# A change to a kernel

A Trainium2 kernel in raw Bass. Each change is traced through the code before it is run; then its result is given, and at the end why.

## The inputs

From the reference program:

~~~python
D_MODEL = 1024
BATCH = 1
SEQ = 512
DEPTH = 2
N_MIXERS = 4
DN_ALPHA = (2.0 * DEPTH) ** 0.25
DN_BETA = (8.0 * DEPTH) ** -0.25
LN_EPS = 1e-5
GDN_HEADS = 8
GDN_DK = D_MODEL // GDN_HEADS
GDN_DV = D_MODEL // GDN_HEADS
GDN_CONV = 4
GDN_CHUNK = 64
RET_HEADS = 4
RET_DK = D_MODEL // RET_HEADS
RET_DV = 2 * D_MODEL // RET_HEADS
RET_CHUNK = 128
RET_ROPE_BASE = 10000.0
GMLP_CHUNK = 128
GMLP_WIDTH = 2 * D_MODEL
GMLP_GROUPS = 8
SB_HEADS = 16
SB_DH = D_MODEL // SB_HEADS
SB_BLOCK = 128
FFN_HIDDEN = ((8 * D_MODEL // 3 + 255) // 256) * 256
FFN_CONV = 3
F32 = jnp.float32
DEPTH_2 = 1
HG_HEADS = 4
HG_HD = 128
HG_WIDTH = HG_HEADS * HG_HD
HG_CHUNK = 64
NSA_HEADS = 8
NSA_KV_HEADS = 2
NSA_HD = 64
NSA_GROUP = NSA_HEADS // NSA_KV_HEADS
NSA_WIDTH = NSA_HEADS * NSA_HD
NSA_KV_WIDTH = NSA_KV_HEADS * NSA_HD
N_BRANCH = 3
CMP_BLOCK = 32
CMP_STRIDE = 16
CMP_HIDDEN = 256
SLC_BLOCK = 64
SLC_TOPK = 16
SLC_Q_CHUNK = 64
WIN = 512
WIN_Q_BLOCK = 128
ROPE_DIM = NSA_HD // 4
def setup_inputs(seed=0):
    out = dict(first_inputs(seed))
    for name, value in second_inputs(seed + 1).items():
        if name != "x":
            out[name + "_2"] = value
    return out
def setup_inputs(seed=0):
    import zlib
    import numpy as np
    out = dict(_drawn_inputs(seed))
    spreads = {}
    factors = {'cond_b': 8.0,
     'ada_b': 4.429,
     'ffn_conv_b': 8.0,
     'gdn_norm_w': 8.0,
     'norm1_g_2': 6.833,
     'hg_norm_g_2': 22.073,
     'q_norm_g_2': 93.804,
     'k_norm_g_2': 30.593,
     'pe_cmp_2': 200.0,
     'norm2_g_2': 20.198,
     'conv_b_2': 20.775}
    for name, (base, spread) in spreads.items():
        noise = np.random.default_rng([zlib.crc32(name.encode()), seed]).standard_normal(out[name].shape)
        drawn = base * np.exp(spread * noise) if base else spread * noise
        out[name] = __import__('jax').numpy.asarray(drawn.astype(out[name].dtype))
    for name, factor in factors.items():
        out[name] = (out[name] * factor).astype(out[name].dtype)
    return out
~~~

## The kernel

This version passes the check below. Parts that the changes do not touch are left out, as marked.

~~~python
from contextlib import ExitStack
import numpy as np
import concourse.bass as bass
from concourse import mybir
ACT = mybir.ActivationFunctionType
ALU = mybir.AluOpType
F32 = mybir.dt.float32
I32 = mybir.dt.int32
AX = mybir.AxisListType.X
P = 128
D = 1024
T = 512
KC = D // P
NT = T // P
# ... lines 15 to 19 left out
GH = 8
RH, RDK, RDV = 4, 256, 512
# ... lines 22 to 24 left out
NCMP = (T - CB) // CS + 1
# ... lines 26 to 33 left out
    def tick(self, *name):
        self.n += 1
        if name:
            self.plan[(self.engine, *name)] = self.n
        return 1
# ... lines 39 to 68 left out
def program(nc, dr, out, plan):
    loads = load_order()
    load_at = {key: n for n, key in enumerate(loads)}
    with ExitStack() as ctx:
        def sb(name, shape, dt=F32):
            return ctx.enter_context(nc.sbuf_tensor(name, shape, dt))
        def sem(name):
            return ctx.enter_context(nc.semaphore(name))
        B = [ctx.enter_context(nc.psum_tensor(f"bank{i}", [P, 512], F32)) for i in range(8)]
        B4 = [b[:, :].rearrange("p (i c) -> p i c", c=P) for b in B]
        pe_done, act_done, dve_done, pool_done = (sem(n) for n in ("pe_done", "act_done", "dve_done", "pool_done"))
# ... lines 80 to 84 left out
        PE, AC, DV, PO = (Steps(plan, e) for e in ("pe", "act", "dve", "pool"))
        DONE = {"pe": pe_done, "act": act_done, "dve": dve_done, "pool": pool_done}
        def at(*name):
            return plan.get(name, 1)
        ring = sb("ring", [P, SLOTS, SLOT])
        XT = sb("XT", [P, KC, T])
        HT = sb("HT", [P, KC, T])
        arena = sb("arena", [P, 21504])
        ident = sb("ident", [P, P])
        maskL = sb("maskL", [P, 7, P])
        maskU = sb("maskU", [P, 7, P])
        causal = sb("causal", [P, 4, P])
        ones = sb("ones", [P, 4, P])
        sel = sb("sel", [GH, GH, P])
        mod = sb("mod", [P, 3, 48])
        mod1 = sb("mod1", [P, 3, 48])
        ada_b = sb("ada_b", [P, 3, 48])
        lnp = sb("lnp", [P, 6, KC, 2])
        ffc = sb("ffc", [P, 3, FC, 2, 4])
        gconv = sb("gconv", [P, 3 * GH, 4])
        gvec = sb("gvec", [P, 16])
        cvec = sb("cvec", [P, 3, KC])
# ... lines 107 to 112 stand in the diff
            v = arena[:, offset:offset + size]
            if len(shape) == 2:
                v = v.rearrange("p (a b) -> p a b", b=shape[1])
            if len(shape) == 3:
# ... lines 117 to 122 stand in the diff
            n = stages.index(stage) if stage in stages else (stages.append(stage) or len(stages) - 1)
            if n and eng is not None:
                for other, steps in (("pe", PE), ("act", AC), ("dve", DV), ("pool", PO)):
# ... lines 126 to 139 left out
        def pe_ada(pe, i, l):
            pe.wait_ge(dve_done, at("dve", "ada", i, l))
            for u in range(4):
                c = 64 + 48 * i + 4 * l + u
                last = nc.tensor.matmul(B[7][:, c:c + 1], ada_acc[l % 2][:, u, :], ones[:, 0, 0:1], start=True, stop=True)
            last.then_inc(pe_done, PE.tick("ada", i, l))
        def dve_ada(dve, i, l, k0=0, k1=KC):
            n = load_at[("ada", i, l)]
            e = int(i == 2)
            if k0 == 0:
                dve.wait_ge(ring_full[n % SLOTS], 16 * (n // SLOTS + 1))
                if l >= 2:
                    dve.wait_ge(pe_done, at("pe", "ada", i, l - 2))
                elif i:
                    dve.wait_ge(pe_done, at("pe", "ada", i - 1, 10 + l))
            w = ring[:, n % SLOTS, :].rearrange("p (u k n) -> p u k n", u=4, k=KC)
            acc = ada_acc[l % 2]
            for k in range(k0, k1):
                if k == 0:
                    ins = nc.vector.tensor_scalar(acc, w[:, :, 0, :], evec[:, e, 0:1], None, ALU.mult)
                else:
                    dve.wait_ge(dve_done, ada_step[0])
                    ins = nc.vector.scalar_tensor_tensor(out=acc, in0=w[:, :, k, :], scalar=evec[:, e, k:k + 1], in1=acc,
                                                         op0=ALU.mult, op1=ALU.add)
                ins.then_inc(dve_done, DV.tick("ada", i, l))
                ada_step[0] = DV.n
            if k1 == KC:
                DV.mark("used", n)
# ... lines 168 to 170 left out
        def pe_residual(pe, tag, key_of, kc, src, per_load, has_mean, has_squares=True):
# ... lines 172 to 180 left out
            for n in range(KC):
                w = units(pe, key_of(n // per_load), kc)
                bank = B[n % 2]
# ... lines 184 to 187 left out
                last.then_inc(pe_done, PE.tick(tag, "proj", n))
# ... lines 189 to 202 left out
        def pe_squares(pe, tag):
            for n in range(KC):
                pe.wait_ge(act_done, at("act", tag, "square", n))
                nc.tensor.matmul(B[3][:, :], ones[:, 1, :], squares[n % 2], start=(n == 0), stop=(n == KC - 1))\
# ... lines 207 to 210 left out
        def pe_up(pe, i):
            tag = f"up{i}"
            begin(None, None, tag)
            for j in range(FC):
# ... lines 215 to 221 left out
                        last = nc.tensor.matmul(B[2 * (j % 2) + half][:, :], w[:, 2 * (j % 2) + half, k, :], HT[:, k, :],
                                                start=(k == 0), stop=(k == KC - 1))
# ... lines 224 to 232 stand in the diff
        ffn_y = region(FC * T, 2, T)
        ffn_u = region(FC * T + 2 * T, 2, T)
        def dve_residual(dve, tag, gate, i):
            begin(dve, "dve", tag)
            g = mod1 if i < 2 else mod
            for n in range(KC):
                dve.wait_ge(pe_done, at("pe", tag, "proj", n))
                nc.vector.scalar_tensor_tensor(out=XT[:, n, :], in0=B[n % 2][:, :], scalar=g[:, i, gate + n:gate + n + 1],
                                               in1=XT[:, n, :], op0=ALU.mult, op1=ALU.add)\
                    .then_inc(dve_done, DV.tick(tag, "res", n))
            DV.mark("end", tag)
        def dve_combine(dve, which, i, sc, sh, scaled):
# ... lines 245 to 248 left out
            nc.vector.tensor_tensor(comb_v[:, 1, :], comb_v[:, 1, :], mod[:, i, sh:sh + KC], ALU.add).then_inc(dve_done, DV.tick())
            nc.vector.tensor_scalar(comb_v[:, 2, :], g, ALPHA if scaled else 1.0, None, ALU.mult).then_inc(dve_done, DV.tick())
            nc.vector.tensor_scalar(comb_v[:, 3, :], b, ALPHA if scaled else 1.0, None, ALU.mult).then_inc(dve_done, DV.tick())
        def dve_layer_norm(dve, tag, stats, which, i, sc, sh, scaled):
# ... lines 253 to 255 left out
            nc.vector.tensor_tensor(rstd, B[3][:, :], mean2, ALU.subtract).then_inc(dve_done, DV.tick())
            dve.wait_ge(dve_done, DV.n)
            nc.vector.tensor_scalar(rstd, rstd, 0.0, None, ALU.max).then_inc(dve_done, DV.tick(tag, "var"))
            for n in range(KC):
                nc.vector.tensor_tensor(XT[:, n, :], XT[:, n, :], B[2][:, :], ALU.subtract).then_inc(dve_done, DV.tick())
                if n == 3:
                    dve.wait_ge(act_done, at("act", tag, "std"))
                    nc.vector.reciprocal(rstd, rstd).then_inc(dve_done, DV.tick())
# ... lines 264 to 270 left out
        def act_layer_norm(act, tag, stats, modulate):
# ... lines 272 to 275 left out
            nc.scalar.activation(rstd, rstd, ACT.Sqrt, bias=gvec[:, 4:5]).then_inc(act_done, AC.tick(tag, "std"))
# ... lines 277 to 285 left out
        def pool_layer_norm(pool, tag):
# ... lines 287 to 290 left out
            last.then_inc(pool_done, PO.tick(tag, "affine"))
            PO.mark("end", tag)
        def act_rms(act, tag, stats):
# ... lines 294 to 301 left out
            nc.scalar.activation(rstd, B[3][:, :], ACT.Sqrt, bias=gvec[:, 5:6]).then_inc(act_done, AC.tick(tag, "std"))
# ... lines 303 to 317 left out
        def conv(dve, out_, src, taps, width):
            nc.vector.tensor_scalar(out_, src[:, :], taps(width - 1), None, ALU.mult).then_inc(dve_done, DV.tick())
            for j in range(1, width):
                dve.wait_ge(dve_done, DV.n)
                last = nc.vector.scalar_tensor_tensor(out=out_[:, j:], in0=src[:, 0:T - j], scalar=taps(width - 1 - j), in1=out_[:, j:],
                                                      op0=ALU.mult, op1=ALU.add)
                if j < width - 1:
                    last.then_inc(dve_done, DV.tick())
            return last
        def dve_up(dve, i):
            tag = f"up{i}"
            begin(dve, "dve", tag)
            for j in range(FC):
# ... lines 331 to 333 left out
                if i == 2:
                    conv(dve, ffn_u[:, s, :], B[2 * s + 1], lambda m: ffc[:, i, j, 1, m:m + 1], 3).then_inc(dve_done, DV.tick())
# ... lines 336 to 350 left out
        def act_up(act, i):
            tag = f"up{i}"
            begin(act, "act", tag)
            for j in range(FC):
                act.wait_ge(dve_done, at("dve", tag, "conv", j))
# ... lines 356 to 358 left out
        def dve_mod(dve, i, c0, c1, l):
# ... lines 360 to 363 left out
            nc.vector.tensor_scalar(mod1[:, i, c0:c1], mod[:, i, c0:c1], 1.0, None, ALU.add).then_inc(dve_done, DV.tick("mod", i, c1))
        o = 0
        OT_g = region(0, GH, T)
        o = GH * T
        G = {}
# ... lines 369 to 373 left out
        ROWS = region(o, T); o += T
        COLS = region(o, NT, P); o += T
# ... lines 376 to 382 left out
        def pe_dense4(pe, key, n0, n1):
            h = key[1]
            w = units(pe, key)
            for n in range(n0, n1):
                u, k = n // KC, n % KC
                if k == 0:
                    if u >= 2:
                        pe.wait_ge(dve_done, at("dve", "gdn", "conv", h, u - 2))
                    elif h and u == 0:
                        pe.wait_ge(dve_done, at("dve", "gdn", "conv", h - 1, 2))
# ... lines 393 to 395 left out
                if k == KC - 1:
                    last.then_inc(pe_done, PE.tick("gdn", "proj", h, u))
            if n1 == 4 * KC:
                used(key)
        def pe_gdn(pe):
# ... lines 401 to 408 left out
            for i in range(NT):
                last = nc.tensor.transpose(B4[3][:, i, :], ROWS[:, i * P:(i + 1) * P], ident[:, :])
            last.then_inc(pe_done, PE.tick("gdn", "cols"))
# ... lines 412 to 458 stand in the diff
                        last.then_inc(pe_done, PE.tick("gdn", "DT", h, l))
# ... lines 460 to 466 stand in the diff
                last.then_inc(pe_done, PE.tick("gdn", "U", h))
                for i in range(NT):
# ... lines 469 to 474 stand in the diff
                    if i:
                        pe.wait_ge(dve_done, at("dve", "gdn", "S", h, i - 1))
                        nc.tensor.matmul(B[2][:, 0:P], G["W4"][:, i, :], gdn_S[:, (i - 1) % 2, :], start=True, stop=True)\
                            .then_inc(pe_done, PE.tick("gdn", "wS", h, i))
                        nc.tensor.matmul(B4[3][:, i, :], gdn_S[:, (i - 1) % 2, :], G["qe4"][:, i, :], start=True, stop=False)
                    pe.wait_ge(dve_done, at("dve", "gdn", "vn", h, i))
                    if i < NT - 1:
                        nc.tensor.matmul(B[5][:, 0:P], G["kd4"][:, i, :], gdn_vn[:, i % 2, :], start=True, stop=True)\
                            .then_inc(pe_done, PE.tick("gdn", "kv", h, i))
                    last = nc.tensor.matmul(B4[3][:, i, :], gdn_vn[:, i % 2, :], G["QK4"][:, i, :], start=(i == 0), stop=True)
# ... lines 485 to 493 stand in the diff
            S1, S2 = G["s1"], G["s2"]
            act.wait_ge(dve_done, at("dve", "gdn", "zeros"))
            act.wait_ge(pe_done, at("pe", "gdn", "ab"))
            nc.scalar.activation(ROWS[32:32 + GH, :], B[3][32:32 + GH, :], ACT.Sigmoid).then_inc(act_done, AC.tick())
            nc.scalar.activation(S1[0:GH, :], B[3][0:GH, :], ACT.Abs, bias=gvec[0:GH, 2:3]).then_inc(act_done, AC.tick())
            nc.scalar.activation(S2[0:GH, :], B[3][0:GH, :], ACT.Relu, bias=gvec[0:GH, 2:3]).then_inc(act_done, AC.tick())
            act.wait_ge(act_done, AC.n)
            nc.scalar.activation(S1[0:GH, :], S1[0:GH, :], ACT.Exp, scale=-1.0).then_inc(act_done, AC.tick())
            nc.scalar.activation(small[0:GH, 40:41], gvec[0:GH, 1:2], ACT.Exp).then_inc(act_done, AC.tick())
            act.wait_ge(act_done, AC.n)
            nc.scalar.activation(S1[0:GH, :], S1[0:GH, :], ACT.Ln, bias=1.0).then_inc(act_done, AC.tick("gdn", "softplus"))
            act.wait_ge(dve_done, at("dve", "gdn", "gc"))
# ... lines 506 to 516 stand in the diff
                nc.scalar.activation(S1, G["qs"], ACT.Square).then_inc(act_done, AC.tick("gdn", "sq", h, 0))
# ... lines 518 to 532 stand in the diff
                nc.scalar.activation(G["U"], B[2][:, :], ACT.Copy).then_inc(act_done, AC.tick())
# ... lines 534 to 548 stand in the diff
            for l in range(4):
                dve_ada(dve, 0, l)
            dve_mod(dve, 0, 0, 16, 3)
            dve.wait_ge(dve_done, DV.n)
            for n in range(KC):
                last = nc.vector.tensor_scalar(HT[:, n, :], XT[:, n, :], mod1[:, 0, 8 + n:9 + n], mod[:, 0, n:n + 1], ALU.mult, ALU.add)
# ... lines 555 to 557 left out
            nc.vector.memset(reset[0:GH, :], 1.0).then_inc(dve_done, DV.tick())
            nc.vector.memset(ROWS, 0.0).then_inc(dve_done, DV.tick("gdn", "zeros"))
            dve.wait_ge(dve_done, DV.n)
            nc.vector.memset(reset[0:GH, 0::P], 0.0).then_inc(dve_done, DV.tick())
            dve.wait_ge(act_done, at("act", "gdn", "softplus"))
            nc.vector.tensor_scalar(small[0:GH, 41:42], small[0:GH, 40:41], -1.0, None, ALU.mult).then_inc(dve_done, DV.tick())
            nc.vector.tensor_tensor(G["s1"][0:GH, :], G["s1"][0:GH, :], G["s2"][0:GH, :], ALU.add).then_inc(dve_done, DV.tick())
            dve.wait_ge(dve_done, DV.n)
            nc.vector.tensor_scalar(G["s1"][0:GH, :], G["s1"][0:GH, :], small[0:GH, 41:42], None, ALU.mult).then_inc(dve_done, DV.tick())
            dve.wait_ge(dve_done, DV.n)
            nc.vector.tensor_tensor_scan(ROWS[0:GH, :], reset[0:GH, :], G["s1"][0:GH, :], 0.0, ALU.mult, ALU.add)\
                .then_inc(dve_done, DV.tick())
            dve.wait_ge(dve_done, DV.n)
            rows4 = ROWS[0:GH, :].rearrange("p (i c) -> p i c", c=P)
            nc.vector.tensor_tensor(G["r14"][0:GH, :, :], rows4[:, :, P - 1:P].to_broadcast([GH, NT, P]), rows4, ALU.subtract)\
                .then_inc(dve_done, DV.tick("gdn", "gc"))
            DV.mark("gdn", "rows")
            dve_conv4(dve, 0, 0)
            dve_conv4(dve, 0, 1)
            dve.wait_ge(pe_done, at("pe", "gdn", "cols"))
            nc.vector.tensor_copy(COLS[:, :, :], B4[3]).then_inc(dve_done, DV.tick())
            dve.wait_ge(pe_done, at("pe", "gdn", "eglb"))
# ... lines 580 to 616 stand in the diff
                    return mask[:, l:l + 1, :].to_broadcast([P, NT, P])
                idb = ident[:, :].rearrange("p (a c) -> p a c", a=1).to_broadcast([P, NT, P])
# ... lines 619 to 625 stand in the diff
                nc.vector.tensor_tensor(G["E4"], idb, G["E4"], ALU.subtract).then_inc(dve_done, DV.tick("gdn", "inv", h, 0))
# ... lines 627 to 645 stand in the diff
                        nc.vector.tensor_copy(gdn_vn[:, 0, :], G["U4"][:, 0, :]).then_inc(dve_done, DV.tick("gdn", "vn", h, 0))
                    else:
# ... lines 648 to 653 stand in the diff
                            nc.vector.tensor_copy(gdn_S[:, 0, :], B[5][:, 0:P]).then_inc(dve_done, DV.tick("gdn", "S", h, 0))
                        else:
                            dve.wait_ge(dve_done, at("dve", "gdn", "S", h, i - 1))
                            nc.vector.scalar_tensor_tensor(out=gdn_S[:, i % 2, :], in0=gdn_S[:, (i - 1) % 2, :], scalar=EGLB[:, h, i:i + 1],
                                                           in1=B[5][:, 0:P], op0=ALU.mult, op1=ALU.add)\
# ... lines 659 to 671 stand in the diff
            begin(pool, "pool", "gdn")
            for h in range(GH):
                pool.wait_ge(act_done, at("act", "gdn", "decay", h))
# ... lines 675 to 681 stand in the diff
        o = 16 * T
        R = {}
        for name in ("q1", "q2", "k1", "k2", "ta", "tb", "tc", "td", "sq0", "sq1", "rs"):
# ... lines 685 to 692 left out
        def pe_ret(pe):
# ... lines 694 to 707 left out
            for h in range(RH):
                X, Y = 4 * (h % 2), 4 - 4 * (h % 2)
                w = slot_of(pe, ("ret_v", h)).rearrange("p (k n) -> p k n", k=KC)
                if h:
                    pe.wait_ge(act_done, at("act", "ret", "std", h - 1))
# ... lines 713 to 717 left out
                pe.wait_ge(pool_done, at("pool", "ret", "rope", h))
# ... lines 719 to 742 left out
                for c in range(4):
                    pe.wait_ge(act_done, at("act", "ret", "sq", h, c))
# ... lines 745 to 747 left out
        def dve_ret(dve):
            begin(dve, "dve", "ret")
            dve.wait_ge(ret_tables_in, 32)
            for h in range(RH):
                X = 4 * (h % 2)
                for n, dsts in ((0, ("ta", "tb")), (2, ("tc", "td"))):
                    if h:
                        dve.wait_ge(pool_done, at("pool", "ret", "rope", h - 1))
                    if n:
                        dve.wait_ge(pool_done, at("pool", "ret", "ropeq", h))
# ... lines 758 to 830 left out
        NX = region(o, 8, T); o += 8 * T
# ... lines 832 to 988 left out
        def dve_hg(dve):
# ... lines 990 to 992 left out
            for h in range(HH):
                b, q, k = BH[:, h, :], QH[:, h, :], KH[:, h, :]
                def diff(t):
# ... lines 996 to 999 left out
                    if kind == "diag":
                        b8 = b.rearrange("p (n e) -> p n e", e=8)
                        ins = nc.vector.tensor_tensor(d.rearrange("p (n e) -> p n e", e=8), b8, b8[:, :, x:x + 1].to_broadcast([P, T // 8, 8]),
                                                      ALU.subtract)
                    elif kind == "level":
# ... lines 1005 to 1009 left out
                        ins = nc.vector.tensor_tensor(dup, up, ref, ALU.subtract)
                    elif kind == "qe":
                        ins = nc.vector.tensor_copy(d, b)
                    else:
                        b4 = tiles(b)
                        ins = nc.vector.tensor_tensor(tiles(d), b4[:, :, P - 1:P].to_broadcast([P, NT, P]), b4, ALU.subtract)
# ... lines 1016 to 1026 left out
                for t, (kind, x) in enumerate(TASKS):
# ... lines 1028 to 1031 left out
                    if kind == "diag":
# ... lines 1033 to 1036 left out
                        ins = nc.vector.scalar_tensor_tensor(out=hgb[f"P{t % 2}"], in0=d, scalar=1.0, in1=q, op0=ALU.min, op1=ALU.mult)
                    elif kind == "level":
                        if x > 3:
                            dve.wait_ge(pe_done, at("pe", "hg", "task", h, t - 1))
                        ins = nc.vector.tensor_tensor(halves(hgb["QL"], x)[1], halves(d, x)[1], halves(q, x)[1], ALU.mult)
                    elif kind == "qe":
                        ins = nc.vector.tensor_tensor(hgb["QE"], d, q, ALU.mult)
                    else:
                        ins = nc.vector.tensor_tensor(hgb[f"P{t % 2}"], d, k, ALU.mult)
# ... lines 1046 to 1054 left out
                for i in range(NT - 1):
                    dve.wait_ge(pe_done, at("pe", "hg", "kv", h, i))
                    if i == 0:
                        ins = nc.vector.tensor_copy(hgS[:, 0, :], B[5][:, 0:P])
                    else:
                        dve.wait_ge(dve_done, DV.n)
                        ins = nc.vector.scalar_tensor_tensor(out=hgS[:, i % 2, :], in0=hgS[:, (i - 1) % 2, :], scalar=small[:, 16 + i:17 + i],
# ... lines 1062 to 1071 left out
        def pool_hg(pool):
            begin(pool, "pool", "hg")
            pool.wait_ge(dve_done, at("dve", "hg", "zeros"))
            for h in range(HH):
                k = KH[:, h, :]
                for t, (kind, x) in enumerate(TASKS[:12]):
                    pool.wait_ge(dve_done, at("dve", "hg", "q", h, t))
                    if kind == "diag":
                        p8 = hgb[f"P{t % 2}"].rearrange("p (n e) -> p n e", e=8)
                        k8 = k.rearrange("p (n e) -> p n e", e=8)
                        ins = nc.gpsimd.tensor_tensor(p8, p8, k8[:, :, x:x + 1].to_broadcast([P, T // 8, 8]), ALU.mult)
                    else:
                        ins = nc.gpsimd.tensor_tensor(halves(hgb["KL"], x)[0], halves(hgb[f"D{t % 2}"], x)[0], halves(k, x)[0], ALU.mult)
# ... lines 1085 to 1116 left out
        SB = (0, 1, 6)
        NORMED = [0, 1, 2, 3, 4, 6, 7]
        GAIN = {0: 0, 1: 0, 2: 0, 3: 0, 4: 1, 6: 2, 7: 3}
        SCALE = ND ** -0.5
# ... lines 1121 to 1196 left out
        def act_nsa(act):
# ... lines 1198 to 1216 left out
            def exp(n):
# ... lines 1218 to 1221 left out
                if b == 0:
                    ins = nc.scalar.activation(tiles(Pn[n % 3])[:, :, 0:NCMP], B4[SB[n % 3]][:, :, 0:NCMP], ACT.Exp, scale=SCALE)
                else:
                    ins = nc.scalar.activation(Pn[n % 3][:, 0:(i + 1) * P], B[SB[n % 3]][:, 0:(i + 1) * P], ACT.Exp, scale=SCALE,
                                               bias=small[:, 20 + n % 3:21 + n % 3], accum_out=small[:, 40 + n % 3:41 + n % 3])
                ins.then_inc(act_done, AC.tick("nsa", "exp", n))
            exp(0)
            for n, (r, g, b, i) in enumerate(ITEMS):
# ... lines 1230 to 1234 left out
                if b == 0:
                    ins = nc.scalar.activation(PTn[n % 2][0:NCMP, :], B[2 + n % 2][0:NCMP, :], ACT.Copy)
                else:
                    ins = nc.scalar.activation(PTn[n % 2][:, 0:(i + 1) * P], B[2 + n % 2][:, 0:(i + 1) * P], ACT.Copy)
                ins.then_inc(act_done, AC.tick("nsa", "pt", n))
            AC.mark("end", "nsa")
        def dve_nsa(dve):
# ... lines 1242 to 1255 left out
            for kv in range(2):
                src = NX[:, 4 + kv, :]
                for a in range(2):
# ... lines 1259 to 1261 left out
                    ins = nc.vector.tensor_tensor(dst, tok, pos, ALU.add)
# ... lines 1263 to 1270 left out
            def front(n):
# ... lines 1272 to 1281 left out
                else:
                    S = B[SB[n % 3]]
                    mx = small[:, 28 + n % 3:29 + n % 3]
                    step(nc.vector.tensor_tensor_reduce(out=S[:, 0:(i + 1) * P], in0=S[:, 0:(i + 1) * P], in1=tri[:, (3 - i) * P:4 * P],
                                                        scale=1.0, scalar=-3e38, op0=ALU.add, op1=ALU.max, accum_out=mx))
# ... lines 1287 to 1479 left out
    last = np.arange(NCMP) * CS + CB - 1
# ... lines 1481 to 1484 left out
    inv = f(10000.0) ** (-np.linspace(0.0, 1.0, RDK // 2, dtype=f))
# ... lines 1486 to 1561 left out
    kc, vc, ks, vs, kw, vw = (w[:, 2560 + P * n:2560 + P * (n + 1)] for n in range(6))
# ... lines 1563 to 1590 left out
~~~

## The check

Each version is built for the chip and then run in the instruction-level simulator with its race detector on. The run must end, and the outputs must be finite and agree with the reference within bounds. A version can fail by a data race, a semaphore race, a deadlock, NaN or inf, wrong values, a read of memory that it has not written, or a refusal by the build. The simulator fills memory that was never written with NaN and refuses most reads of bytes that still belong to an earlier tile.

## Change 1, to the kernel above

~~~diff
--- before.py
+++ after.py
@@ -107,6 +107,7 @@
         evec = sb("evec", [P, 2, KC])
         wab = sb("wab", [P, KC, 64])
         small = sb("small", [P, 64])
+        rqk = sb("rqk", [P, 16])
         comb_v = sb("comb_v", [P, 4, KC])
         def region(offset, *shape):
             size = int(np.prod(shape))
@@ -117,6 +118,7 @@
                 v = v.rearrange("p (a b c) -> p a b c", b=shape[1], c=shape[2])
             return v
         block = ctx.enter_context(nc.Block())
+        conv_step = [0]
         ada_step = [0]
         stages = []
         def begin(eng, me, stage):
@@ -224,9 +226,10 @@
                 last.then_inc(pe_done, PE.tick(tag, "proj", j))
                 if j % 2:
                     used(("up", i, j // 2))
-                    if i < 2:
-                        pe_ada(pe, i + 1, j // 2)
+                    if i < 2 and j > 1:
+                        pe_ada(pe, i + 1, j // 2 - 1)
             if i < 2:
+                pe_ada(pe, i + 1, 10)
                 pe_ada(pe, i + 1, 11)
             PE.mark("end", tag)
         hidden = region(0, FC, T)
@@ -412,47 +415,56 @@
             for h in range(GH):
                 last = nc.tensor.matmul(B[4][:, 4 * h:4 * h + 4], sel[:, h, :], EGL[0:GH, :], start=True, stop=True)
             last.then_inc(pe_done, PE.tick("gdn", "eglb"))
+            pe.wait_ge(dve_done, at("dve", "gdn", "eglb"))
+            nc.tensor.matmul(B[4][:, :], sel[:, 0, :], ROWS[0:GH, :], start=True, stop=True).then_inc(pe_done, PE.tick("gdn", "gcb", 0))
             pe_dense4(pe, ("gdn", 0), 16, 32)
             for h in range(GH):
                 def fill(part):
                     if h + 1 < GH:
                         pe_dense4(pe, ("gdn", h + 1), 2 * part, 2 * part + 2)
-                pe.wait_ge(act_done, at("act", "gdn", "sq", h, 0))
-                nc.tensor.matmul(B[2][:, :], ones[:, 0, :], G["s1"], start=True, stop=True).then_inc(pe_done, PE.tick("gdn", "ssq", h, 0))
-                pe.wait_ge(act_done, at("act", "gdn", "sq", h, 1))
+                for m, sq in enumerate(("s14", "s24")):
+                    pe.wait_ge(act_done, at("act", "gdn", "sq", h, m))
+                    for i in range(NT):
+                        last = nc.tensor.matmul(B[2][:, 4 * m + i:4 * m + i + 1], G[sq][:, i, :], ones[:, 0, 0:1], start=True, stop=True)
+                last.then_inc(pe_done, PE.tick("gdn", "ssq", h))
+                fill(0)
                 if h:
-                    pe.wait_ge(dve_done, at("dve", "gdn", "out", h - 1))
-                nc.tensor.matmul(B[3][:, :], ones[:, 0, :], G["s2"], start=True, stop=True).then_inc(pe_done, PE.tick("gdn", "ssq", h, 1))
-                if h == 0:
-                    pe.wait_ge(dve_done, at("dve", "gdn", "eglb"))
-                nc.tensor.matmul(B[4][:, :], sel[:, h, :], ROWS[0:GH, :], start=True, stop=True).then_inc(pe_done, PE.tick("gdn", "gcb", h))
-                pe.wait_ge(act_done, at("act", "gdn", "std", h))
+                    pe.wait_ge(act_done, at("act", "gdn", "oc", h - 1))
+                pe.wait_ge(dve_done, at("dve", "gdn", "rqk", h))
+                for m, bank in ((1, 2), (0, 3)):
+                    for i in range(NT):
+                        last = nc.tensor.matmul(B4[bank][:, i, :], rqk[:, 4 * m + i:4 * m + i + 1].to_broadcast([P, P]), ident[:, :],
+                                                start=True, stop=True)
+                    last.then_inc(pe_done, PE.tick("gdn", "rb", h, m))
                 for i in range(NT):
-                    last = nc.tensor.transpose(B4[2][:, i, :], G["vs4"][:, i, :], ident[:, :])
+                    last = nc.tensor.transpose(B4[6][:, i, :], G["vs4"][:, i, :], ident[:, :])
                 last.then_inc(pe_done, PE.tick("gdn", "vtok", h))
                 pe.wait_ge(dve_done, at("dve", "gdn", "khat", h))
-                for i in range(NT):
-                    last = nc.tensor.transpose(B4[3][:, i, :], G["ks4"][:, i, :], ident[:, :])
-                last.then_inc(pe_done, PE.tick("gdn", "ktok", h))
                 for i in range(NT):
                     last = nc.tensor.matmul(B4[5][:, i, :], G["ks4"][:, i, :], G["ks4"][:, i, :], start=True, stop=True)
                 last.then_inc(pe_done, PE.tick("gdn", "kk", h))
                 for i in range(NT):
+                    last = nc.tensor.transpose(B4[2][:, i, :], G["ks4"][:, i, :], ident[:, :])
+                last.then_inc(pe_done, PE.tick("gdn", "ktok", h))
+                pe.wait_ge(dve_done, at("dve", "gdn", "qhat", h))
+                pe.wait_ge(act_done, at("act", "gdn", "vb", h))
+                for i in range(NT):
                     last = nc.tensor.matmul(B4[6][:, i, :], G["ks4"][:, i, :], G["qs4"][:, i, :], start=True, stop=True)
                 last.then_inc(pe_done, PE.tick("gdn", "qk", h))
-                fill(0)
                 pe.wait_ge(dve_done, at("dve", "gdn", "L", h))
                 for i in range(NT):
                     last = nc.tensor.transpose(B4[5][:, i, :], G["L4"][:, i, :], ident[:, :])
                 last.then_inc(pe_done, PE.tick("gdn", "LT", h))
                 fill(1)
+                fill(2)
                 for l in range(1, 7):
-                    pe.wait_ge(dve_done, at("dve", "gdn", "inv", h, l - 1))
+                    pe.wait_ge(dve_done, at("dve", "gdn", "D", h, l - 1))
                     for i in range(NT):
                         last = nc.tensor.matmul(B4[5][:, i, :], G["LT4"][:, i, :], G["D4"][:, i, :], start=True, stop=True)
                     last.then_inc(pe_done, PE.tick("gdn", "LD", h, l))
-                    fill(2 * l)
+                    fill(2 * l + 1)
                     pe.wait_ge(dve_done, at("dve", "gdn", "Tm", h, l))
+                    pe.wait_ge(dve_done, at("dve", "gdn", "inv", h, l - 1))
                     if l < 6:
                         for i in range(NT):
                             last = nc.tensor.matmul(B4[6][:, i, :], G["E4"][:, i, :], G["Tm4"][:, i, :], start=True, stop=True)
@@ -460,7 +472,8 @@
                     for i in range(NT):
                         last = nc.tensor.matmul(B4[4][:, i, :], G["Tm4"][:, i, :], G["E4"][:, i, :], start=True, stop=True)
                     last.then_inc(pe_done, PE.tick("gdn", "TE", h, l))
-                    fill(2 * l + 1)
+                    if l < 6:
+                        fill(2 * l + 2)
                 pe.wait_ge(dve_done, at("dve", "gdn", "inv", h, 6))
                 for i in range(NT):
                     last = nc.tensor.matmul(B4[2][:, i, :], G["E4"][:, i, :], G["vb4"][:, i, :], start=True, stop=True)
@@ -469,6 +482,9 @@
                     last = nc.tensor.matmul(B4[3][:, i, :], G["kb4"][:, i, :], G["E4"][:, i, :], start=True, stop=True)
                 last.then_inc(pe_done, PE.tick("gdn", "W", h))
                 fill(14)
+                if h + 1 < GH:
+                    nc.tensor.matmul(B[4][:, :], sel[:, h + 1, :], ROWS[0:GH, :], start=True, stop=True)\
+                        .then_inc(pe_done, PE.tick("gdn", "gcb", h + 1))
                 pe.wait_ge(act_done, at("act", "gdn", "UW", h))
                 pe.wait_ge(pool_done, at("pool", "gdn", "qe", h))
                 for i in range(NT):
@@ -485,9 +501,15 @@
                     if i == 1:
                         fill(15)
                 last.then_inc(pe_done, PE.tick("gdn", "o", h))
+                pe.wait_ge(act_done, at("act", "gdn", "osq", h))
+                for i in range(NT):
+                    last = nc.tensor.matmul(B[2][:, i:i + 1], G["s14"][:, i, :], ones[:, 3, 0:1], start=True, stop=True)
+                last.then_inc(pe_done, PE.tick("gdn", "oss", h))
                 pe_ada(pe, 0, 4 + h)
-                pe.wait_ge(act_done, at("act", "gdn", "osq", h))
-                nc.tensor.matmul(B[2][:, :], ones[:, 3, :], G["s1"], start=True, stop=True).then_inc(pe_done, PE.tick("gdn", "oss", h))
+                pe.wait_ge(dve_done, at("dve", "gdn", "ro", h))
+                for i in range(NT):
+                    last = nc.tensor.matmul(B4[5][:, i, :], rqk[:, 8 + i:9 + i].to_broadcast([P, P]), ident[:, :], start=True, stop=True)
+                last.then_inc(pe_done, PE.tick("gdn", "rob", h))
             PE.mark("end", "gdn")
         def act_gdn(act):
             begin(act, "act", "gdn")
@@ -506,11 +528,20 @@
             nc.scalar.activation(ROWS[64:64 + GH, :], ROWS[0:GH, :], ACT.Exp).then_inc(act_done, AC.tick())
             nc.scalar.activation(ROWS[96:96 + GH, :], G["r1"][0:GH, :], ACT.Exp).then_inc(act_done, AC.tick())
             nc.scalar.activation(EGL[0:GH, :], ROWS[0:GH, P - 1::P], ACT.Exp).then_inc(act_done, AC.tick("gdn", "rows"))
+            def decays(h):
+                act.wait_ge(pe_done, at("pe", "gdn", "gcb", h))
+                if h:
+                    act.wait_ge(pool_done, at("pool", "gdn", "qe", h - 1))
+                nc.scalar.activation(G["eg"], B[4][:, :], ACT.Exp).then_inc(act_done, AC.tick("gdn", "eg", h))
+                act.wait_ge(dve_done, at("dve", "gdn", "diff", h))
+                nc.scalar.activation(G["dp"], G["dp"], ACT.Exp, scale=-1.0).then_inc(act_done, AC.tick())
+                nc.scalar.activation(G["dn"], G["dn"], ACT.Exp).then_inc(act_done, AC.tick("gdn", "decay", h))
+            decays(0)
             for h in range(GH):
                 for u, (src, dst) in enumerate((("cq", "qs"), ("ck", "ks"), ("cv", "vs"))):
                     act.wait_ge(dve_done, at("dve", "gdn", "conv", h, u))
                     if h and u == 0:
-                        act.wait_ge(dve_done, at("dve", "gdn", "out", h - 1))
+                        act.wait_ge(dve_done, at("dve", "gdn", "gated", h - 1))
                         act.wait_ge(pe_done, at("pe", "gdn", "oss", h - 1))
                     nc.scalar.activation(G[dst], G[src], ACT.Silu).then_inc(act_done, AC.tick("gdn", "silu", h, u))
                 act.wait_ge(act_done, AC.n)
@@ -518,15 +549,12 @@
                 nc.scalar.activation(S2, G["ks"], ACT.Square).then_inc(act_done, AC.tick("gdn", "sq", h, 1))
                 act.wait_ge(pe_done, at("pe", "gdn", "proj", h, 3))
                 nc.scalar.activation(G["zs"], B[1][:, :], ACT.Silu).then_inc(act_done, AC.tick("gdn", "z", h))
-                act.wait_ge(pe_done, at("pe", "gdn", "ssq", h, 0))
-                nc.scalar.activation(G["r1"], B[2][:, :], ACT.Sqrt, bias=gvec[:, 5:6]).then_inc(act_done, AC.tick("gdn", "stdq", h))
-                act.wait_ge(pe_done, at("pe", "gdn", "ssq", h, 1))
-                nc.scalar.activation(G["r2"], B[3][:, :], ACT.Sqrt, bias=gvec[:, 5:6]).then_inc(act_done, AC.tick("gdn", "std", h))
-                act.wait_ge(pe_done, at("pe", "gdn", "gcb", h))
-                nc.scalar.activation(G["eg"], B[4][:, :], ACT.Exp).then_inc(act_done, AC.tick("gdn", "eg", h))
-                act.wait_ge(dve_done, at("dve", "gdn", "diff", h))
-                nc.scalar.activation(G["dp"], G["dp"], ACT.Exp, scale=-1.0).then_inc(act_done, AC.tick())
-                nc.scalar.activation(G["dn"], G["dn"], ACT.Exp).then_inc(act_done, AC.tick("gdn", "decay", h))
+                act.wait_ge(pe_done, at("pe", "gdn", "ssq", h))
+                nc.scalar.activation(rqk[:, 0:8], B[2][:, 0:8], ACT.Sqrt, bias=gvec[:, 5:6]).then_inc(act_done, AC.tick("gdn", "std", h))
+                act.wait_ge(pe_done, at("pe", "gdn", "vtok", h))
+                for i in range(NT):
+                    last = nc.scalar.activation(G["vb4"][:, i, :], B4[6][:, i, :], ACT.Copy, scale=COLS[:, i, 32 + h:33 + h])
+                last.then_inc(act_done, AC.tick("gdn", "vb", h))
                 act.wait_ge(pe_done, at("pe", "gdn", "LT", h))
                 nc.scalar.activation(G["LT"], B[5][:, :], ACT.Copy).then_inc(act_done, AC.tick("gdn", "LT", h))
                 act.wait_ge(pe_done, at("pe", "gdn", "W", h))
@@ -534,15 +562,38 @@
                 nc.scalar.activation(G["W"], B[3][:, :], ACT.Copy).then_inc(act_done, AC.tick("gdn", "UW", h))
                 act.wait_ge(pe_done, at("pe", "gdn", "o", h))
                 nc.scalar.activation(S1, B[3][:, :], ACT.Square).then_inc(act_done, AC.tick("gdn", "osq", h))
+                nc.scalar.activation(OT_g[:, h, :], B[3][:, :], ACT.Copy, scale=gvec[:, 0:1]).then_inc(act_done, AC.tick("gdn", "oc", h))
                 act.wait_ge(pe_done, at("pe", "gdn", "oss", h))
-                nc.scalar.activation(G["r1"], B[2][:, :], ACT.Sqrt, bias=gvec[:, 5:6]).then_inc(act_done, AC.tick("gdn", "ostd", h))
+                nc.scalar.activation(rqk[:, 8:12], B[2][:, 0:4], ACT.Sqrt, bias=gvec[:, 5:6]).then_inc(act_done, AC.tick("gdn", "ostd", h))
+                if h + 1 < GH:
+                    decays(h + 1)
             AC.mark("end", "gdn")
-        def dve_conv4(dve, h, u):
-            dve.wait_ge(pe_done, at("pe", "gdn", "proj", h, u))
-            if h:
-                dve.wait_ge(act_done, at("act", "gdn", "silu", h - 1, u))
-            conv(dve, G[("cq", "ck", "cv")[u]], B[u % 2], lambda m: gconv[:, u * GH + h, m:m + 1], 4)\
-                .then_inc(dve_done, DV.tick("gdn", "conv", h, u))
+        def dve_conv4(dve, h, u, j0=0, j1=4):
+            out_, src = G[("cq", "ck", "cv")[u]], B[u % 2]
+            if j0 == 0:
+                dve.wait_ge(pe_done, at("pe", "gdn", "proj", h, u))
+                if h:
+                    dve.wait_ge(act_done, at("act", "gdn", "silu", h - 1, u))
+            for j in range(j0, j1):
+                tap = gconv[:, u * GH + h, 3 - j:4 - j]
+                if j == 0:
+                    ins = nc.vector.tensor_scalar(out_, src[:, :], tap, None, ALU.mult)
+                else:
+                    dve.wait_ge(dve_done, conv_step[0])
+                    ins = nc.vector.scalar_tensor_tensor(out=out_[:, j:], in0=src[:, 0:T - j], scalar=tap, in1=out_[:, j:],
+                                                         op0=ALU.mult, op1=ALU.add)
+                ins.then_inc(dve_done, DV.tick("gdn", "conv", h, u))
+                conv_step[0] = DV.n
+        def dve_diff(dve, h, i0, i1):
+            if i0 == 0:
+                dve.wait_ge(pe_done, at("pe", "gdn", "gcb", h))
+                if h == 0:
+                    dve.wait_ge(act_done, at("act", "gdn", "eg", h))
+            for i in range(i0, i1):
+                gcc = COLS[:, i, h:h + 1]
+                nc.vector.tensor_scalar(G["dp4"][:, i, :], B4[4][:, i, :], gcc, 0.0, ALU.subtract, ALU.max)
+                nc.vector.tensor_scalar(G["dn4"][:, i, :], B4[4][:, i, :], gcc, 0.0, ALU.subtract, ALU.min)\
+                    .then_inc(dve_done, DV.tick("gdn", "diff", h))
         def dve_gdn(dve):
             begin(dve, "dve", "gdn")
             dve.wait_ge(act_done, at("act", "conditions"))
@@ -580,37 +631,29 @@
             nc.vector.tensor_copy(small[:, 8:40], B[4][:, 0:32]).then_inc(dve_done, DV.tick("gdn", "eglb"))
             dve.wait_ge(dve_done, DV.n)
             nc.vector.tensor_tensor(COLS[:, :, 40:48], COLS[:, :, 32:40], COLS[:, :, 64:72], ALU.mult).then_inc(dve_done, DV.tick())
+            dve.wait_ge(dve_done, DV.n)
+            dve_diff(dve, 0, 0, NT)
             dve_conv4(dve, 0, 2)
             for h in range(GH):
-                gcc = COLS[:, :, h:h + 1]
                 beta, bg, el = COLS[:, :, 32 + h:33 + h], COLS[:, :, 40 + h:41 + h], COLS[:, :, 96 + h:97 + h]
-                dve.wait_ge(pe_done, at("pe", "gdn", "gcb", h))
-                dve.wait_ge(act_done, at("act", "gdn", "eg", h))
-                for i in range(NT):
-                    nc.vector.tensor_scalar(G["dp4"][:, i, :], B4[4][:, i, :], gcc[:, i, :], 0.0, ALU.subtract, ALU.max)
-                    last = nc.vector.tensor_scalar(G["dn4"][:, i, :], B4[4][:, i, :], gcc[:, i, :], 0.0, ALU.subtract, ALU.min)
-                last.then_inc(dve_done, DV.tick("gdn", "diff", h))
-                nc.vector.reciprocal(G["r2"], G["r2"]).then_inc(dve_done, DV.tick())
-                dve.wait_ge(dve_done, DV.n)
-                nc.vector.tensor_tensor(G["ks"], G["ks"], G["r2"], ALU.mult).then_inc(dve_done, DV.tick())
-                nc.vector.reciprocal(G["r1"], G["r1"]).then_inc(dve_done, DV.tick())
-                dve.wait_ge(dve_done, DV.n)
-                nc.vector.scalar_tensor_tensor(out=G["qs"], in0=G["qs"], scalar=float(P) ** -0.5, in1=G["r1"], op0=ALU.mult, op1=ALU.mult)\
-                    .then_inc(dve_done, DV.tick("gdn", "khat", h))
-                dve.wait_ge(pe_done, at("pe", "gdn", "vtok", h))
-                for i in range(NT):
-                    last = nc.vector.tensor_scalar(G["vb4"][:, i, :], B4[2][:, i, :], beta[:, i, :], None, ALU.mult)
-                dve.wait_ge(pe_done, at("pe", "gdn", "ktok", h))
-                for i in range(NT):
-                    nc.vector.tensor_scalar(G["kb4"][:, i, :], B4[3][:, i, :], bg[:, i, :], None, ALU.mult)
-                    last = nc.vector.tensor_scalar(G["kd4"][:, i, :], B4[3][:, i, :], el[:, i, :], None, ALU.mult)
-                last.then_inc(dve_done, DV.tick())
+                dve.wait_ge(act_done, at("act", "gdn", "std", h))
+                nc.vector.reciprocal(rqk[:, 0:8], rqk[:, 0:8]).then_inc(dve_done, DV.tick("gdn", "rqk", h))
+                dve.wait_ge(pe_done, at("pe", "gdn", "rb", h, 1))
+                nc.vector.tensor_tensor(G["ks"], G["ks"], B[2][:, :], ALU.mult).then_inc(dve_done, DV.tick("gdn", "khat", h))
+                dve.wait_ge(pe_done, at("pe", "gdn", "rb", h, 0))
+                nc.vector.scalar_tensor_tensor(out=G["qs"], in0=G["qs"], scalar=float(P) ** -0.5, in1=B[3][:, :], op0=ALU.mult, op1=ALU.mult)\
+                    .then_inc(dve_done, DV.tick("gdn", "qhat", h))
                 dve.wait_ge(pool_done, at("pool", "gdn", "decay", h))
                 dve.wait_ge(pe_done, at("pe", "gdn", "kk", h))
                 for i in range(NT):
                     last = nc.vector.scalar_tensor_tensor(out=G["L4"][:, i, :], in0=B4[5][:, i, :], scalar=beta[:, i, :],
                                                           in1=G["dp4"][:, i, :], op0=ALU.mult, op1=ALU.mult)
                 last.then_inc(dve_done, DV.tick("gdn", "L", h))
+                dve.wait_ge(pe_done, at("pe", "gdn", "ktok", h))
+                for i in range(NT):
+                    nc.vector.tensor_scalar(G["kb4"][:, i, :], B4[2][:, i, :], bg[:, i, :], None, ALU.mult)
+                    last = nc.vector.tensor_scalar(G["kd4"][:, i, :], B4[2][:, i, :], el[:, i, :], None, ALU.mult)
+                last.then_inc(dve_done, DV.tick())
                 dve.wait_ge(pe_done, at("pe", "gdn", "qk", h))
                 nc.vector.tensor_tensor(G["QK"], B[6][:, :], G["dn"], ALU.mult).then_inc(dve_done, DV.tick())
                 def level(mask, l):
@@ -619,7 +662,7 @@
                 dve.wait_ge(dve_done, DV.n)
                 nc.vector.tensor_tensor(G["D4"], G["L4"], level(maskL, 0), ALU.mult).then_inc(dve_done, DV.tick())
                 dve.wait_ge(dve_done, DV.n)
-                nc.vector.tensor_tensor(G["D4"], idb, G["D4"], ALU.subtract).then_inc(dve_done, DV.tick())
+                nc.vector.tensor_tensor(G["D4"], idb, G["D4"], ALU.subtract).then_inc(dve_done, DV.tick("gdn", "D", h, 0))
                 dve.wait_ge(act_done, at("act", "gdn", "LT", h))
                 nc.vector.tensor_tensor(G["E4"], G["LT4"], level(maskU, 0), ALU.mult).then_inc(dve_done, DV.tick())
                 dve.wait_ge(dve_done, DV.n)
@@ -627,19 +670,14 @@
                 for l in range(1, 7):
                     dve.wait_ge(pe_done, at("pe", "gdn", "LD", h, l))
                     nc.vector.tensor_tensor(G["Tm4"], B4[5], level(maskL, l), ALU.mult).then_inc(dve_done, DV.tick("gdn", "Tm", h, l))
+                    dve_ada(dve, 0, 4 + h, l - 1, l)
                     if l < 6:
                         dve.wait_ge(pe_done, at("pe", "gdn", "DT", h, l))
-                        nc.vector.tensor_tensor(G["D"], G["D"], B[6][:, :], ALU.subtract).then_inc(dve_done, DV.tick())
+                        nc.vector.tensor_tensor(G["D"], G["D"], B[6][:, :], ALU.subtract).then_inc(dve_done, DV.tick("gdn", "D", h, l))
                     dve.wait_ge(pe_done, at("pe", "gdn", "TE", h, l))
                     nc.vector.tensor_tensor(G["E"], G["E"], B[4][:, :], ALU.subtract).then_inc(dve_done, DV.tick("gdn", "inv", h, l))
-                    dve_ada(dve, 0, 4 + h, l - 1, l)
-                    if l % 2 == 1 and h + 1 < GH:
-                        if l == 1:
-                            dve_conv4(dve, h + 1, 0)
-                        if l == 3:
-                            dve_conv4(dve, h + 1, 1)
-                        if l == 5:
-                            dve_conv4(dve, h + 1, 2)
+                    if h + 1 < GH:
+                        dve_conv4(dve, h + 1, (l - 1) // 2, 2 * ((l - 1) % 2), 2 * ((l - 1) % 2) + 2)
                 dve.wait_ge(act_done, at("act", "gdn", "UW", h))
                 for i in range(NT):
                     if i == 0:
@@ -648,6 +686,8 @@
                         dve.wait_ge(pe_done, at("pe", "gdn", "wS", h, i))
                         nc.vector.tensor_tensor(gdn_vn[:, i % 2, :], G["U4"][:, i, :], B[2][:, 0:P], ALU.subtract)\
                             .then_inc(dve_done, DV.tick("gdn", "vn", h, i))
+                    if h + 1 < GH:
+                        dve_diff(dve, h + 1, i, i + 1)
                     if i < NT - 1:
                         dve.wait_ge(pe_done, at("pe", "gdn", "kv", h, i))
                         if i == 0:
@@ -659,13 +699,13 @@
                                 .then_inc(dve_done, DV.tick("gdn", "S", h, i))
                     if i < 2:
                         dve_ada(dve, 0, 4 + h, 6 + i, 7 + i)
+                dve.wait_ge(act_done, at("act", "gdn", "oc", h))
+                nc.vector.tensor_tensor(OT_g[:, h, :], OT_g[:, h, :], G["zs"], ALU.mult).then_inc(dve_done, DV.tick("gdn", "gated", h))
                 dve.wait_ge(act_done, at("act", "gdn", "ostd", h))
-                nc.vector.reciprocal(G["r1"], G["r1"]).then_inc(dve_done, DV.tick())
+                nc.vector.reciprocal(rqk[:, 8:12], rqk[:, 8:12]).then_inc(dve_done, DV.tick("gdn", "ro", h))
+                dve.wait_ge(pe_done, at("pe", "gdn", "rob", h))
                 dve.wait_ge(dve_done, DV.n)
-                nc.vector.scalar_tensor_tensor(out=OT_g[:, h, :], in0=B[3][:, :], scalar=gvec[:, 0:1], in1=G["r1"], op0=ALU.mult, op1=ALU.mult)\
-                    .then_inc(dve_done, DV.tick())
-                dve.wait_ge(dve_done, DV.n)
-                nc.vector.tensor_tensor(OT_g[:, h, :], OT_g[:, h, :], G["zs"], ALU.mult).then_inc(dve_done, DV.tick("gdn", "out", h))
+                nc.vector.tensor_tensor(OT_g[:, h, :], OT_g[:, h, :], B[5][:, :], ALU.mult).then_inc(dve_done, DV.tick("gdn", "out", h))
             dve_mod(dve, 0, 16, 48, 11)
             DV.mark("end", "gdn")
         def pool_gdn(pool):
@@ -675,7 +715,7 @@
                 nc.gpsimd.tensor_tensor(G["dp4"], G["dp4"], causal[:, 0:1, :].to_broadcast([P, NT, P]), ALU.mult)
                 nc.gpsimd.tensor_tensor(G["dn4"], G["dn4"], causal[:, 1:2, :].to_broadcast([P, NT, P]), ALU.mult)\
                     .then_inc(pool_done, PO.tick("gdn", "decay", h))
-                pool.wait_ge(dve_done, at("dve", "gdn", "khat", h))
+                pool.wait_ge(dve_done, at("dve", "gdn", "qhat", h))
                 nc.gpsimd.tensor_tensor(G["qe"], G["qs"], G["eg"], ALU.mult).then_inc(pool_done, PO.tick("gdn", "qe", h))
             PO.mark("end", "gdn")
         OT_r = region(0, 16, T)
~~~

### Trace

1. The hunks in diff order.
 - `rqk` [P,16] is a new SBUF tensor of 64 bytes per partition. `conv_step` is a Python counter.
 - `pe_up`: `pe_ada` is shifted by one load (B[7], `ada_acc`).
 - `pe_gdn`: `gcb` 0 is hoisted. Column sums go to B[2] columns 0:8. `rb` broadcasts go to B[2] and B[3], `vtok` to B[6], `ktok` to B[2]. `LD` waits on `D`, and the `inv` wait moves after `LD`. The fills are renumbered. `gcb` h+1 goes to B[4], and `oss`/`rob` go to B[2]/B[5].
 - `act_gdn`: `decays`, `std` into `rqk`, `vb`, `oc` and `ostd`.
 - DVE: conv is split into taps, and `dve_diff` is spread over the scan. There are new `rqk`, `khat`, `qhat`, `D`, `gated`, `ro` and `out` steps.
 - Pool: `qe` waits on `qhat`.

2. `pe_up`. Odd j gives j//2 = 0, 1, 2, ...; for j > 1 the calls are l = j//2 - 1, then 10 and 11 after the loop. If FC is 22, j = 3 gives 0 and j = 21 gives 9, so all twelve loads are covered once. FFN_HIDDEN = 2816 = 22·128 confirms 22. The DVE waits on `ada` l-2, which still comes in order. The unseen middle of `dve_up` decides its pacing, but a later PE call only delays. Nothing is found here.

3. New operands. `G[sq][:, i, :]` as lhsT with `ones[:, 0, 0:1]` as rhs gives one token per partition in B[2] column 4m+i. Then `rqk[:, c:c+1].to_broadcast([P, P])` against `ident` gives out[m,n] = rqk[n], which is the per-token factor on every partition. m=1 is k in B[2], read by `khat`; m=0 is q in B[3], read by `qhat`. Each `rqk` column is written by the `std` or `ostd` activation before its reciprocal; columns 12:16 are never read. The definitions of `s14` and `s24` are left out. The shapes and values agree.

4. Is B[2] or B[3] overwritten too early?
 - `ssq` h waits for `sq` h, which ACT runs after `ostd` h-1, the last reader of B[2] columns 0:4.
 - `rb` waits for `rqk` h, which follows `std` h reading B[2], and for `oc` h-1, which reads B[3].
 - `ktok` follows the `khat` wait, so B[2] has been read. U follows `inv` 6, after the DVE reads of `ktok`.
 - `vtok` in B[6] follows the previous head's D 5 read, through `Tm` 6. `qk` waits for `vb`.

 These closed.

5. Fills and conv. fill(0) opens u=0 in B[0] and waits for conv(h,2), which for h ≥ 1 ran at levels 5 and 6 of head h-1. Part 3 completes u=0 at l=1, part 7 completes u=1 at l=3, and part 11 completes u=2 at l=5. DVE takes conv u = (l-1)//2 after `inv` l, when the projection is already issued. Part 8 comes after TE 3 and waits for conv(h+1,0), which ends at level 2. Part 12 comes after TE 5 and waits for conv(h+1,1), which ends at level 4. Each tap after the first waits for `conv_step[0]`, the tap before it. No cycle appears.

6. `decays(0)` sits before the head loop. PE issues `gcb` 0 after DVE's `eglb`, ACT's `eg` reads B[4], and DVE's diff follows `eg`. The second half of `pe_dense4` needs only convs 0 and 1, already issued on DVE. There is no circular wait.

7. `dve_diff` for h+1 ≥ 1 waits for `gcb` h+1 only: `if h == 0:` guards the wait on `eg`. Can DVE read B[4] while ACT's `eg` reads it? ACT's `eg` h+1 comes after `ostd` h, hence after `vn`(h,3). `dve_diff(dve, h + 1, 3, 4)` is issued right after `vn`(h,3), and nothing ACT waits on follows it. So the last slice of diff has no semaphore order with `eg`. The Trainium skill counts two engines reading one bank and quadrant at once as a collision. In time, PE's `o`, ACT's two passes, `oss` and `ostd` stand between, so actual overlap is unlikely. The gap remains open as a possible read-read conflict.

8. The level loop. The old code had `pe.wait_ge(dve_done, at("dve", "gdn", "inv", h, l - 1))` before `LD`. The new code has `pe.wait_ge(dve_done, at("dve", "gdn", "D", h, l - 1))`, with the `inv` wait after `LD`. `LD` reads `G["LT4"]` and `G["D4"]` and writes B[5].
 - For l=1 the awaited tick is D(h,0), on `nc.vector.tensor_tensor(G["D4"], idb, G["D4"], ALU.subtract)`.
 - The next DVE line is `dve.wait_ge(act_done, at("act", "gdn", "LT", h))`, followed by the E4 product and `inv`(h,0). So `inv`(h,0) implied ACT's copy; D(h,0) is incremented before that wait.

9. Does another path order ACT's copy before `LD` 1? The copy is `nc.scalar.activation(G["LT"], B[5][:, :], ACT.Copy)`, started by PE's `LT`.
 - PE between `LT` and `LD` 1 has fill(1) and fill(2). Their n are 2 to 5, so k is 2 to 5 of u=0 and the k==0 waits do not run. For h=7 both fills are empty.
 - DVE before D(h,0) waits for pool `decay`, `kk`, `ktok` and `qk`. The ACT work behind these is `vb`, `std` and `decay`, all earlier than `LT` on ACT.
 - The PE block from `LT` to `LD` is printed whole, and no act wait is in it.

 So `LD`(h,1) is unordered with ACT's write of `G["LT"]`, and PE's write of B[5] is unordered with ACT's read of that bank. This holds for every head. At l=2 the D 1 tick comes after DT 1, which PE issued after waiting `inv` 0, so later levels are ordered.

10. The remaining places, briefly. `LD` l overwrites B[5] after `Tm` l-1 was awaited by PE. DT and TE wait for `inv` l-1, so E4 and B[4] are ordered. `rob` in B[5] follows `ro`, which comes after S(h,2). `silu` waits for `gated` and `decays` for `qe`, so `zs`, `qs` and `eg` are safe. `gcb` h+1 in B[4] follows `inv` 6.

11. Weighing. The firmest fault is at `LD`(h,1): the moved wait dropped the only dependency on ACT's LT copy, for both `G["LT4"]` and bank B[5]. Timing may hide it, since DVE's L-to-D chain is long against one ACT copy, so values may come out right. A race detector that follows semaphore order should report it already at head 0. The unordered B[4] reads are second. The forecast is a data race.

Verdict before the run: it fails with a data race (chance of passing: 8 in 100).

### Result

The version failed with a data race.

~~~text
RaceCondition: Single-core race (core 0)
READ(arena) without proper synchronization with prior op WRITE(arena) which is Activation instruction #47, but this READ is only synchronized with Activation instructions through #46.
Prior Instruction I-6847 : ACT Activation wait:S[pe_done]>=22 out=[dt.float32@arena_set+11264:[[21504, 128], [1, 512]]] in=[dt.float32@bank5_set:[[512, 128], [1, 512]], 0, 1, 0] func=ActivationFunctionType.Copy  update:S[act_done]++1
Current Instruction I-254 :  PE Matmult wait:S[dve_done]>=82 out=[dt.float32@bank5_set:[[512, 128], [1, 128]]] in=[dt.float32@arena_set+11776:[[21504, 128], [1, 128]], dt.float32@arena_set+11264:[[21504, 128], [1, 128]]] start_tensor_calc=True stop_tensor_calc=True tile_size=(128, 128) tile_position=(0, 0) 
~~~

## Trying a fix

Step 9 found this: instruction I-254 reads the arena at 11264 (`LT4`) after `dve_done` 82 alone, while ACT's #47, I-6847, writes it. `LD` 1 needs an ACT wait on `LT`. Step 7's open `B[4]` reads get `diff` awaited before `eg` too.

~~~diff
--- before.py
+++ after.py
@@ -460,4 +460,6 @@
                 for l in range(1, 7):
                     pe.wait_ge(dve_done, at("dve", "gdn", "D", h, l - 1))
+                    if l == 1:
+                        pe.wait_ge(act_done, at("act", "gdn", "LT", h))
                     for i in range(NT):
                         last = nc.tensor.matmul(B4[5][:, i, :], G["LT4"][:, i, :], G["D4"][:, i, :], start=True, stop=True)
@@ -533,4 +535,5 @@
                 if h:
                     act.wait_ge(pool_done, at("pool", "gdn", "qe", h - 1))
+                    act.wait_ge(dve_done, at("dve", "gdn", "diff", h))
                 nc.scalar.activation(G["eg"], B[4][:, :], ACT.Exp).then_inc(act_done, AC.tick("gdn", "eg", h))
                 act.wait_ge(dve_done, at("dve", "gdn", "diff", h))
~~~

The ACT wait orders both the `LT4` read and the overwrite of `B[5]` behind the copy, which needs only PE's earlier `LT`, so no cycle forms. For h above 0, `diff` finishes inside the preceding head's scan, before anything that needs `eg`, and head 0 keeps its old order. A second race hidden behind the first, likely in left-out code or in reused arena space, is the remaining risk; the printed paths look ordered. Chance of passing: 82 in 100.

The patched version passed the check.

The run confirms the first cure: with the direct ACT wait the race is gone and no deadlock appears. It does not prove the `diff` hunk, which no run tested alone and no message asked for; the patched version was not run on a chip. Given up are `LD` 1 running beside ACT's copy and, for h > 0, `eg` running beside the last `diff` slice, both unsafe overlaps. Later `LD` levels may still start before `inv` l-1.

## Why change 1 failed

The deciding rule is the Trainium skill's architecture page: engines run independently and only semaphores order them. Before the change, PE's wait on `inv`(h,0) carried DVE's own wait on ACT's `LT` copy.

For `B[4]` the rule is on its PSUM page: two engines in one bank and quadrant at once collide, reads against reads included. Before the change, DVE's wait on `eg` for every head kept them apart.

On a chip, the first fault could give stale weights or `PSUM_COLLISION`. DVE's long chain before D(h,0) may usually hide it (not run).

The trace in hindsight. The forecast was right, by the right cause. Steps 8 and 9 decided it: the moved wait, and no other path from the `LT` copy to `LD` 1.

Step 9 leans on left-out lines: "printed whole" does not hold for the inside of `pe_dense4` and `units`, though at h=7 the fills are empty and the message settles head 0.

Step 7's second fault, `diff` slice 3 against `eg` in B[4], appears in no message. The printed code gives the two reads no semaphore order. The patched version orders them: for h > 0, `act.wait_ge(dve_done, at("dve", "gdn", "diff", h))` precedes `eg`, and head 0 keeps DVE's wait on `eg`.

To carry over. When a wait is replaced by one on an earlier tick of the same engine, list what the producer does and waits for between the two ticks: each order among these that the consumer needs, such as another engine's write of an operand or read of a PSUM bank, must still reach the consumer.
